# A change to a kernel

A Trainium2 kernel in raw Bass. Each change is traced through the code before it is run; then its result is given, and at the end why.

## The inputs

From the reference program:

~~~python
D_MODEL = 1024
BATCH = 1
SEQ = 256
DEPTH = 2
DEC_BATCH = 8
DEC_SEQ = 1
PAST_LEN = 2048
PAGE_SIZE = 128
N_MIX = 4
N_HEADS = 4
HEAD_DIM = 64
MIX_WIDTH = N_HEADS * HEAD_DIM
RWKV_W_RANK = 64
RWKV_A_RANK = 64
RWKV_G_RANK = 128
RWKV_COLS = 3 * MIX_WIDTH + RWKV_W_RANK + RWKV_A_RANK + RWKV_G_RANK
HGRN_COLS = 4 * MIX_WIDTH
RET_COLS = 4 * MIX_WIDTH
MLSTM_QK = 2 * MIX_WIDTH
MLSTM_COLS = 4 * MIX_WIDTH + 2 * N_HEADS
GATE_COLS = N_MIX * D_MODEL
IN_COLS = RWKV_COLS + HGRN_COLS + RET_COLS + MLSTM_COLS + GATE_COLS
MLSTM_CONV = 4
CHUNK = 64
RET_THETA = 10000.0
PEER_HEADS = 8
PEER_N_KEYS = 128
PEER_N_EXPERTS = PEER_N_KEYS * PEER_N_KEYS
PEER_TOPK = 16
PEER_QDIM = 128
PEER_QHALF = PEER_QDIM // 2
PEER_BLOCK = 256
NORM_EPS = 1e-6
RWKV_GN_EPS = 64e-5
HEAD_NORM_EPS = 1e-5
MASK_NEG = -1e30
LB_FLOOR = 1e-30
kernel_name = 'hybrid_rwkv7_hgrn2_retnet_mlstm_peer_step'
~~~

The reference program's inputs, by name, type and shape:

~~~text
x_prompt: float32 [1, 256, 1024]
x_sample: float32 [8, 1, 1024]
state_rwkv_shift: float32 [2, 8, 1024]
state_rwkv_S: float32 [2, 8, 4, 64, 64]
state_hgrn_S: float32 [2, 8, 4, 64, 64]
state_ret_S: float32 [2, 8, 4, 64, 64]
state_mlstm_conv: float32 [2, 8, 3, 512]
state_mlstm_C: float32 [2, 8, 4, 64, 64]
state_mlstm_n: float32 [2, 8, 4, 64]
state_mlstm_m: float32 [2, 8, 4]
ln1_g: float32 [2, 1024]
w_in: float32 [2, 1024, 8200]
rwkv_mu: float32 [2, 1024]
rwkv_w0: float32 [2, 256]
rwkv_w_up: float32 [2, 64, 256]
rwkv_a0: float32 [2, 256]
rwkv_a_up: float32 [2, 64, 256]
rwkv_g_up: float32 [2, 128, 256]
rwkv_k_k: float32 [2, 256]
rwkv_k_a: float32 [2, 256]
rwkv_r_k: float32 [2, 256]
rwkv_ln_g: float32 [2, 256]
rwkv_ln_b: float32 [2, 256]
hgrn_lb_logits: float32 [2, 256]
hgrn_norm_g: float32 [2, 256]
mlstm_conv_w: float32 [2, 4, 512]
mlstm_conv_b: float32 [2, 512]
mlstm_ig_b: float32 [2, 4]
mlstm_fg_b: float32 [2, 4]
mlstm_norm_g: float32 [2, 256]
w_branch: float32 [2, 4, 256, 1024]
w_out: float32 [2, 1024, 1024]
ln2_g: float32 [2, 1024]
peer_w_q: float32 [2, 1024, 1024]
peer_keys: float32 [2, 8, 2, 128, 64]
peer_u: float32 [2, 16384, 1024]
peer_v: float32 [2, 16384, 1024]
lnf_g: float32 [1024]
~~~

## The kernel

This version passes the check below. Parts that the changes do not touch are left out, as marked.

~~~python
from contextlib import ExitStack
import numpy as np
import concourse.bass as bass
from concourse import mybir
F32 = mybir.dt.float32
U32 = mybir.dt.uint32
ALU = mybir.AluOpType
ACT = mybir.ActivationFunctionType
AX_X = mybir.AxisListType.X
P = 128
D = 1024
KT = D // P
SEQ = 256
NS = 8
N = SEQ + NS
L = 2
# ... lines 17 to 19 left out
TT = SEQ // P
CH = 64
NCH = SEQ // CH
EXPERTS = 128 * 128
PH = 8
TOPK = 16
SLOTS = PH * TOPK
PAST = 2048
BLOCK = 2048
# ... lines 29 to 34 stand in the diff
GATES_AT = (3, 10, 2, 1)
VAR_BANKS = (0, 1, 4, 5, 6, 7, 0, 1)
BRANCH_BANKS = (0, 1, 4, 5)
BRANCH_SLOTS = (4, 0, 1, 2)
STRETCHES = (1, 3, 4, 5, 7, 8, 9, 11, 12, 13, 14, 16)
EXP_AT = (4, 13)
# ... lines 41 to 47 stand in the diff
PAR = dict(mu=(0, 8), w0=(8, 2), a0=(10, 2), kk=(12, 2), ka=(14, 2), rk=(16, 2), ln_g=(18, 2), ln_b=(20, 2),
           hg=(22, 2), mg=(24, 2), cw=(26, 16), cb=(42, 4), ln1=(46, 8), ln2=(54, 8), ig_b=(62, 1), fg_b=(63, 1))
NPAR = 64
NGLOB = 8 + 2 * L
V_F, V_K, V_Q, V_V, V_RW = 0, 3, 6, 9, 12
# ... lines 53 to 55 left out
def constants():
# ... lines 57 to 79 left out
    half = HD // 2
# ... lines 81 to 84 left out
    rot = np.zeros((P, P))
# ... lines 86 to 114 left out
    at, n = {}, 0
    for k, v in t.items():
        at[k] = (n, v.shape[1])
        n += v.shape[1]
    return np.concatenate([np.asarray(v, np.float32) for v in t.values()], 1).astype(np.float32), at, n
_, CONST_AT, NCONST = constants()
ARENA = 22352
def build(nc, A, O):
    with ExitStack() as ctx:
        def sb(name, shape, dt=F32):
            return ctx.enter_context(nc.sbuf_tensor(name, shape, dt))
        sems = {}
        def sem(name, per_layer=True):
            s = ctx.enter_context(nc.semaphore(name))
            if per_layer:
                sems[name] = s
            return s
        x = sb("x", [P, KT, N])
        const = sb("const", [P, NCONST])
# ... lines 134 to 144 left out
        m_old = sb("m_old", [4, NS])
        xn = sb("xn", [P, KT, N])
        ring = sb("ring", [P, 5, BLOCK])
# ... lines 148 to 156 left out
        ps = ctx.enter_context(nc.psum_tensor("ps", [P, 8, 512], F32))
        def C(name, n=None):
            a, w = CONST_AT[name]
            return const[:, a:a + (n or w)]
# ... lines 161 to 163 left out
        def carve(*shape, at=None, dt=F32):
            n = int(np.prod(shape))
            if at is None:
                at = top[0]
                top[0] += n
            assert at + n <= ARENA, (at, n)
            v = arena[:, at:at + n]
            if dt != F32:
                v = v.bitcast(dt)
            if len(shape) == 1:
                return v
            names = " ".join(f"d{i}" for i in range(len(shape)))
            return v.rearrange(f"p ({names}) -> p {names}", **{f"d{i}": s for i, s in enumerate(shape)})
# ... lines 177 to 186 left out
        loga, aa, kk, kn, kka, t1 = [carve(PR, N) for _ in range(6)]
# ... lines 188 to 195 left out
        xt = carve(8, P, at=RW * N + 8 * P)
        alt, kbt = carve(TT, 256), carve(TT, 256)
        vc = carve(NCH, 256)
        bv = carve(TT, 256, at=mix - 2 * PR * N)
# ... lines 200 to 212 left out
        rows = carve(10, N)
# ... lines 214 to 224 left out
        svt, svt2 = carve(PR, P), carve(PR, P)
# ... lines 226 to 229 left out
        po = carve(4, 2, HD)
        pn = carve(1)
        sa, sab = carve(HD), carve(HD)
        more_gates = carve(6, N)
        rs8 = carve(8, N, at=mix)
        fg8 = carve(8, N, at=mix + 8 * N)
        merged = carve(8, N, at=mix)
        used_up = [t for t in range(32) if t not in (HG + 6, HG + 7, RT + 6, RT + 7, ML + 6, ML + 7)]
        gates = [proj[:, t, :] for t in used_up] + [more_gates[:, t, :] for t in range(32 - len(used_up))]
        rstd = yy[:, 0, :]
        top[0] = 0
        xtok = carve(3, D)
        eidx = carve(TT, SLOTS)
        gate_w = carve(TT, SLOTS)
# ... lines 244 to 250 stand in the diff
        qpe = carve(PH, SEQ)
        qz = carve(PH, NS * PH)
        sc0 = carve(PH * 2, P)
        xrep = carve(KT, P)
# ... lines 255 to 261 stand in the diff
        v16 = carve(PH, 2, TOPK)
        i16 = carve(PH, 2, TOPK, dt=U32)
        i16f = carve(PH, 2, TOPK)
        t16 = carve(PH, TOPK)
        j16 = carve(PH, TOPK, dt=U32)
        ja, jb = carve(PH, TOPK, dt=U32), carve(PH, TOPK, dt=U32)
# ... lines 268 to 286 stand in the diff
        once = {name: sem(name, False) for name in ("sp_once", "pool_zero", "dve_lb", "act_lb")}
        def S(name):
            return once[name] if name in once else sems[name]
        w_full = [sem(f"w_full{j}", False) for j in range(5)]
        w_free = [sem(f"w_free{j}", False) for j in range(5)]
        bank_full = [sem(f"bank_full{j}", False) for j in range(8)]
        bank_free = [sem(f"bank_free{j}", False) for j in range(8)]
        value_full = [sem(f"value_full{j}", False) for j in range(VB)]
        out_done = sem("out_done")
# ... lines 296 to 307 stand in the diff
            steps = PE_STEPS if name.startswith("pe_") else ACT_STEPS
            return steps.index(name.split("_")[1]) + 1
        def take(e, s, n):
            e.wait_ge(s, n)
            e.sem_clear(s)
        class Own:
            def __init__(self, e, name):
                self.e, self.s, self.n = e, sem(name, False), 0
            def clear(self):
                self.e.sem_clear(self.s)
                self.n = 0
            def __call__(self, ins):
                ins.then_inc(self.s, 1)
                self.n += 1
                self.e.wait_ge(self.s, self.n)
# ... lines 323 to 330 stand in the diff
        def bc(ap, k, shape):
            return ap.unsqueeze(k).to_broadcast(shape)
        @block.sync
        def _(e):
            e.dma_start(x[:, :, :], A["x"]).then_inc(S("sp_once"), 16)
            e.dma_start(const[:, :], A["const"]).then_inc(S("sp_once"), 16)
            e.dma_start(glob[:, :], A["glob"]).then_inc(S("sp_once"), 16)
            with e.Fori(0, L) as l:
                def lay(name):
                    return A[name][bass.ds(l, 1)]
# ... lines 341 to 347 left out
                def block_of(j, n):
                    take(e, w_free[j], 1)
                    e.dma_start(ring[:, j, :], A["w"][bass.ds(n, 1)].rearrange("a p c -> p (a c)")).then_inc(w_full[j], 16)
                for j in range(4):
                    block_of(j, l * N_BLOCKS + j)
                e.wait_ge(S("act_step"), step("act_hv"))
# ... lines 354 to 358 left out
                def spread(u, v):
                    for q in range(2):
                        to = kv[q * HD:q * HD + HD, u % VB, :].rearrange("d (r t) -> d r t", r=PR)
                        e.dma_start(to, by_value[q, at1(v), :, :].to_broadcast([HD, PR, SEQ])).then_inc(value_full[u % VB], 16)
# ... lines 363 to 376 left out
                e.dma_start(O["p_hg"][bass.ds(l, 1)].rearrange("a p c -> p (a c)"), hfin[:, :, :].rearrange("p a b -> p (a b)")).then_inc(S("sp_hfin"), 16)
                e.wait_ge(S("dve_sbd"), NCH + 1)
                e.dma_start(O["p_rw"][bass.ds(l, 1)].rearrange("a p c -> p (a c)"), sbd[:, :, :].rearrange("p a b -> p (a b)")).then_inc(S("sp_rw"), 16)
# ... lines 380 to 384 left out
                e.wait_ge(S("act_step"), step("act_svt"))
                e.dma_start(O["scratch"][0:NGLA * NS, :], svt[0:NGLA * NS, :, :].rearrange("p a b -> p (a b)")).then_inc(S("sp_svw"), 16)
# ... lines 387 to 389 left out
                for n, v in enumerate((V_V, V_V + 1, V_V + 2, RW_V)):
                    src = O["scratch"][v * NS:(v + 1) * NS, :].rearrange("b (h c) -> (b h) c", c=HD)
                    e.dma_start(gvv[:, n, :], bc(src, 1, [32, 4, HD])).then_inc(S("sp_svr"), 16)
                e.wait_ge(S("dve_shift"), 1)
                e.dma_start(O["shift"][bass.ds(l, 1)].rearrange("a p c -> p (a c)"), out_shift[:, :, :].rearrange("p a b -> p (a b)")).then_inc(S("sp_out"), 16)
# ... lines 395 to 403 left out
                e.wait_ge(S("act_step"), step("act_conv"))
                e.wait_ge(S("dve_rows"), 1)
                for name, src in (("conv", out_conv[:, :, :, :].rearrange("p a b c -> p (a b c)")), ("m", out_m[:, :]),
                                  ("st", st[:, :, :, :].rearrange("p a b c -> p (a b c)")), ("st_n", st_n[:, :])):
                    e.dma_start(O[name][bass.ds(l, 1)].rearrange("a p c -> p (a c)"), src).then_inc(S("sp_out"), 16)
                e.wait_ge(S("dve_x"), KT)
                e.dma_start(keys[:, :, :].rearrange("p a b -> p (a b)"), lay("keys").rearrange("a p c -> p (a c)")).then_inc(S("sp_keys"), 16)
                e.wait_ge(S("dve_route"), 2)
                e.dma_start(O["scratch_i"][:, :], eidx_s[0:NS * PH, :]).then_inc(S("sp_sw"), 16)
                e.dma_start(O["scratch_g"][:, :], gate_s[0:NS * PH, :]).then_inc(S("sp_sw"), 16)
                e.wait_ge(S("sp_sw"), 32)
                e.dma_start(es, O["scratch_i"].rearrange("r (g j) -> (r g) j", j=8).bitcast(U32)).then_inc(S("sp_sr"), 16)
                e.dma_start(gs, O["scratch_g"].rearrange("r (g j) -> (r g) j", j=8)).then_inc(S("sp_sr"), 16)
# ... lines 417 to 430 left out
        def _(e):
            mm = e.matmul
            def bank(b, n=N, lo=0):
                return ps[:, b, lo:lo + n]
# ... lines 435 to 442 left out
            with e.Fori(0, L) as l:
                sum_squares(sqs, 1)
                e.wait_ge(S("dve_xn"), 1)
                def half_tile(t, half):
# ... lines 447 to 451 left out
                    for kt in range(4 * half, 4 * half + 4):
                        at = b * D + kt * P
# ... lines 454 to 459 left out
                nothing = C("zero", P)
# ... lines 461 to 471 left out
                def gate_tiles(n, banks=2):
                    for g in [next(gate) for _ in range(n)]:
# ... lines 474 to 477 left out
                        for kt in range(KT):
                            at = (g % 2) * D + kt * P
# ... lines 480 to 622 left out
                m.then_inc(S("pe_step"), 1)
# ... lines 624 to 636 left out
                m.then_inc(S("pe_step"), 1)
                e.wait_ge(S("act_step"), step("act_em"))
                causal(1, qr, kq, proj[:, ML + 4:ML + 6, :])
                e.wait_ge(S("dve_sv"), 1)
                e.wait_ge(S("act_step"), step("act_sv"))
# ... lines 642 to 644 left out
                m.then_inc(S("pe_step"), 1)
                gate_tiles(GATES_AT[0])
                e.wait_ge(S("dve_sa"), 1)
                mm(bank(7, HD), C("quads"), sa, start=True, stop=True).then_inc(S("pe_step"), 1)
# ... lines 649 to 652 left out
                mm(bank(5, 32, 128), pn.to_broadcast([P, P]), C("samples"), start=True, stop=True).then_inc(S("pe_step"), 1)
# ... lines 654 to 657 left out
                m.then_inc(S("pe_step"), 1)
                gate_tiles(GATES_AT[3])
                e.wait_ge(S("act_step"), step("act_ysq"))
                e.wait_ge(S("dve_yc"), 1)
                for t in range(8):
                    if t >= 6:
                        e.wait_ge(S("act_var"), t - 5)
                    mm(bank(VAR_BANKS[t]), C("headmean"), rs8[:, t, :], start=True, stop=True).then_inc(S("pe_var"), 1)
# ... lines 666 to 669 left out
                for o in range(KT):
# ... lines 671 to 673 left out
                    for m_, b in enumerate(BRANCH_BANKS):
                        take(e, bank_free[b], 1)
                        for k in range(2):
                            at = (o % 2) * D + (2 * m_ + k) * P
                            m = mm(bank(b), ring[:, j, at:at + P], yy[:, 2 * m_ + k, :], start=k == 0, stop=k == 1)
                        m.then_inc(bank_full[b], 1)
                e.wait_ge(S("dve_mg"), 1)
                def project(src, tag, done):
                    for o in range(KT):
# ... lines 683 to 687 left out
                        for kt in range(KT):
                            at = (o % 2) * D + kt * P
# ... lines 690 to 695 left out
                for o in range(KT + 1):
                    if o < KT:
# ... lines 698 to 701 left out
                        for kt in range(KT):
                            at = (o % 2) * D + kt * P
                            m = mm(bank(6 + o % 2), ring[:, o // 2, at:at + P], xn[:, kt, :], start=kt == 0, stop=kt == KT - 1)
                        m.then_inc(S("pe_wq"), 1)
                    if o:
                        h = o - 1
                        e.wait_ge(S("act_q"), 2 * o)
                        mm(bank(h // 2, 256, 256 * (h % 2)), qpe[:, h, 0:P], keys[:, h, :], start=True, stop=True).then_inc(S("pe_ps"), 1)
# ... lines 710 to 713 left out
                e.wait_ge(S("act_ps"), 5)
                for tt in range(3):
                    for g in range(2):
                        b = 2 + 2 * tt + g
                        for k in range(4):
                            kt = 4 * g + k
                            if tt < 2:
                                m = e.transpose(ps[:, b, k * P:k * P + P], xn[:, kt, tt * P:tt * P + P], C("ident"))
                            else:
                                m = mm(bank(b, P, k * P), xrep[:, kt, :], C("ident"), start=True, stop=True)
                m.then_inc(S("pe_step"), 1)
                e.wait_ge(S("act_step"), step("act_xt"))
# ... lines 726 to 738 stand in the diff
        def _(e):
            own = Own(e, "act_own")
            act = e.activation
            def bank(b, n=N, lo=0, p0=0, p1=P):
                return ps[p0:p1, b, lo:lo + n]
            def eps(i):
                a = CONST_AT["eps"][0]
                return const[:, a + i:a + i + 1]
            def root(k, to):
                e.wait_ge(S("pe_ss"), k)
                act(to, bank(0), ACT.Sqrt, bias=eps(0), scale=1.0 / D).then_inc(S("act_rt"), 1)
# ... lines 750 to 753 left out
            with e.Fori(0, L) as l:
# ... lines 755 to 758 left out
                def column_tile(t, dst):
                    b = t % 2
                    take(e, bank_full[b], 1)
                    act(dst, bank(b), ACT.Copy).then_inc(bank_free[b], 1)
# ... lines 763 to 769 left out
                with e.Fori(0, HD // 16) as i:
                    for u in range(16):
                        e.wait_ge(out_done, i * 16 + u + 1)
                        e.sem_inc(S("act_turn"), 1)
                        act(win[:, u % 4, :], const[:, bass.ds(CONST_AT["place"][0] + HD - 1 - i * 16 - u, P)], ACT.Copy).then_inc(win_full, 1)
# ... lines 775 to 783 left out
                def gate_tiles(n, banks=2):
                    for g in [next(gate) for _ in range(n)]:
                        b = banks + g % 2
                        take(e, bank_full[b], 1)
                        act(gates[g], bank(b), ACT.Sigmoid if g >= EARLY_GATES else ACT.Copy).then_inc(bank_free[b], 1)
# ... lines 789 to 793 left out
                e.wait_ge(S("pe_step"), step("pe_lr"))
# ... lines 795 to 797 left out
                for pr in range(PR):
                    act(gg[:, pr, :], bank(6 + pr), ACT.Copy).then_inc(S("act_wag"), 1)
# ... lines 800 to 802 left out
                e.wait_ge(S("pe_step"), step("pe_kk"))
# ... lines 804 to 807 left out
                e.wait_ge(S("dve_cum"), 1)
# ... lines 809 to 813 left out
                e.wait_ge(S("pe_step"), step("pe_tr"))
                e.wait_ge(S("pool_kz"), 1)
                for tt in range(TT):
                    src = bank(4, 256, 256 * tt)
# ... lines 818 to 823 left out
                e.wait_ge(S("pe_step"), step("pe_bv"))
                act(bv[:, :, :].rearrange("p a b -> p (a b)"), bank(2, 512), ACT.Copy).then_inc(S("act_step"), 1)
                for c in range(NCH):
                    e.wait_ge(S("pe_y"), c + 1)
                    act(yy[:, 0:2, c * CH:c * CH + CH], bank(5, 2 * CH).rearrange("p (a b) -> p a b", b=CH), ACT.Copy).then_inc(S("act_y"), 1)
                def causal(mixer):
# ... lines 830 to 832 left out
                    act(ktok[:, :, :].rearrange("p a b -> p (a b)"), bank(5, 512), ACT.Copy).then_inc(S("act_cv"), 1)
# ... lines 834 to 842 left out
                    act(sfin[:, :, :].rearrange("p a b -> p (a b)"), bank(6, 256), ACT.Copy).then_inc(S("act_co"), 1)
                    e.wait_ge(S("act_co"), mixer + 1)
                    e.dma_start(O["p_ret" if not mixer else "p_ml"][bass.ds(l, 1)].rearrange("a p c -> p (a c)"), sfin[:, :, :].rearrange("p a b -> p (a b)")).then_inc(S("sp_dfin"), 16)
                    if mixer:
                        e.dma_start(O["p_n"][bass.ds(l, 1)].rearrange("a p c -> p (a c)"), nfin).then_inc(S("sp_dfin"), 16)
                causal(0)
                e.wait_ge(S("pe_step"), step("pe_if"))
                act(rows[0:4, 0, :], ps[0:4, 2, 0:N], ACT.Identity, bias=V("ig_b")[0:4, :])
                act(rows[0:4, 1, :], ps[0:4, 3, 0:N], ACT.Identity, bias=V("fg_b")[0:4, :]).then_inc(S("act_step"), 1)
                e.wait_ge(S("dve_r1"), 1)
                own(act(rows[0:4, 3, :], rows[0:4, 2, :], ACT.Exp, scale=-1.0))
                act(rows[0:4, 3, :], rows[0:4, 3, :], ACT.Ln, bias=const[0:4, CONST_AT["eps"][0] + 3:CONST_AT["eps"][0] + 4]).then_inc(S("act_step"), 1)
# ... lines 855 to 857 left out
                e.wait_ge(S("dve_cv"), 1)
                for t in range(4):
                    dst, src = (qr, kq)[t // 2][:, t % 2, :], cv[:, t, :]
                    act(dst[:, 0:SEQ], src[:, 0:SEQ], ACT.Silu, bias=V("cb", t))
                    act(dst[:, SEQ:N], src[:, SEQ:288].rearrange("p (b j) -> p b j", j=4)[:, :, 3], ACT.Silu, bias=V("cb", t)).then_inc(S("act_silu"), 1)
# ... lines 863 to 867 left out
                e.wait_ge(S("pe_step"), step("pe_rows"))
# ... lines 869 to 872 left out
                e.wait_ge(S("dve_dt"), 1)
# ... lines 874 to 878 left out
                act(sv[:, :, V_V + 2, :], proj[:, ML + 4:ML + 6, SEQ:N], ACT.Copy).then_inc(S("act_step"), 1)
                e.wait_ge(S("pe_step"), step("pe_svt"))
                act(svt[0:NGLA * NS, :, :].rearrange("p a b -> p (a b)"), bank(5, 256, p1=NGLA * NS), ACT.Copy)
                act(svt2[0:(NVEC - NGLA) * NS, :, :].rearrange("p a b -> p (a b)"), bank(6, 256, p1=(NVEC - NGLA) * NS), ACT.Copy).then_inc(S("act_step"), 1)
# ... lines 883 to 902 left out
                for o in range(KT + 1):
                    if o < KT:
                        e.wait_ge(S("pe_wq"), o + 1)
                        act(qpe[:, o, :], bank(6 + o % 2, SEQ), ACT.Copy).then_inc(S("act_q"), 1)
                        own_cols = qz[:, o, :].rearrange("p (b h) -> p b h", h=PH)[:, :, o]
                        act(own_cols, bank(6 + o % 2, NS, SEQ), ACT.Copy).then_inc(S("act_q"), 1)
                        if o % 2:
                            e.sem_inc(w_free[o // 2], 1)
                    if o and o % 2 == 0:
                        b = o // 2 - 1
                        e.wait_ge(S("pe_ps"), o)
                        act(sc0[:, 4 * b:4 * b + 4, :].rearrange("p a b -> p (a b)"), bank(b, 512), ACT.Copy).then_inc(S("act_ps"), 1)
                e.wait_ge(S("pe_ps"), PH + 1)
                act(sc_s[0:NS * PH, :, :].rearrange("p a b -> p (a b)"), ps[0:NS * PH, 4, 0:256], ACT.Copy).then_inc(S("act_ps"), 1)
                e.wait_ge(S("pe_step"), step("pe_xt"))
                for tt in range(3):
                    for g in range(2):
                        i = act(xtok[:, tt, g * 512:g * 512 + 512], bank(2 + 2 * tt + g, 512), ACT.Copy)
                i.then_inc(S("act_step"), 1)
                e.wait_ge(S("pe_ps"), PH + 2)
                for b in range(4):
                    a = act(sc1[:, 4 * b:4 * b + 4, :].rearrange("p a b -> p (a b)"), bank(b, 512), ACT.Copy)
                a.then_inc(S("act_ps"), 1)
                def numerators(n, p1=P, nh=PH):
# ... lines 927 to 947 stand in the diff
        def _(e):
            own = Own(e, "pool_own")
            tt_ = e.tensor_tensor
            for t in (keyz, vpad, upad):
                n = len(t.shape) - 1
                names = " ".join(f"d{i}" for i in range(n))
                idx = tuple(slice(None) for _ in t.shape)
# ... lines 955 to 963 stand in the diff
                    for q in range(2):
                        h = slice(HD * q, HD * q + HD)
                        i = e.tensor_copy(keyz[h, n, q, :, :], src[h, :, :])
                    return i
                e.wait_ge(S("dve_hg"), 1)
                with e.Fori(0, HD // 4) as i:
                    own.clear()
# ... lines 971 to 977 left out
                e.wait_ge(S("dve_kr"), 1)
# ... lines 979 to 1006 left out
                own(tt_(big2, over_v(RW_KKA), bc(sab, 1, [P, 16, HD]), ALU.mult))
                own(tt_(rw, rw, big2, ALU.add))
                own(tt_(big2, over_v(RW_K), bc(gvv[:, 3, :], 1, [P, 16, HD]), ALU.mult))
                own(tt_(rw, rw, big2, ALU.add))
                own(tt_(big2, rw, over_v(RW_R), ALU.mult))
# ... lines 1012 to 1039 stand in the diff
            own = Own(e, "dve_own")
            tt_, ts, stt = e.tensor_tensor, e.tensor_scalar, e.scalar_tensor_tensor
            def bank(b, n=N, lo=0, p0=0, p1=P):
                return ps[p0:p1, b, lo:lo + n]
            def squares(sq_):
                tt_(sq_[:, :, :], x[:, :, :], x[:, :, :], ALU.mult).then_inc(S("dve_sq"), 1)
            def norm(k, gain):
                e.wait_ge(S("act_rt"), k)
                own(e.reciprocal(rstd, rstd))
                for kt in range(KT):
# ... lines 1050 to 1057 left out
            tt_(la, lg, bc(small[:, 0:2], 1, [P, L, PR]), ALU.subtract).then_inc(S("dve_lb"), 1)
# ... lines 1059 to 1065 left out
            with e.Fori(0, L) as l:
# ... lines 1067 to 1073 left out
                e.wait_ge(S("act_step"), step("act_hg"))
# ... lines 1075 to 1085 left out
                e.sem_inc(S("dve_hg"), 1)
# ... lines 1087 to 1102 left out
                e.wait_ge(S("act_step"), step("act_proj"))
# ... lines 1104 to 1118 left out
                tt_(t1, kk, kk, ALU.mult).then_inc(S("dve_kk2"), 1)
                e.wait_ge(S("act_step"), step("act_kk"))
# ... lines 1121 to 1135 left out
                tt_(kb, al, loga[:, :, 0:SEQ], ALU.subtract).then_inc(S("dve_cum"), 1)
# ... lines 1137 to 1140 left out
                e.wait_ge(S("act_step"), step("act_e"))
# ... lines 1142 to 1145 left out
                tt_(kb, kn[:, :, 0:SEQ], e_n, ALU.mult).then_inc(S("dve_kr"), 1)
# ... lines 1147 to 1159 left out
                e.tensor_copy(xt, ident8).then_inc(S("dve_inv"), 1)
# ... lines 1161 to 1176 left out
                for c in range(NCH):
# ... lines 1178 to 1185 left out
                    for pr in range(PR):
                        at = c * CH + CH - 1
# ... lines 1188 to 1228 left out
                for j in range(4):
                    for t in range(4):
                        w = V("cw", 4 * t + j)
                        src = cpad[:, t, j:j + 288]
# ... lines 1233 to 1256 left out
                for h in range(H):
                    src = bank(h // 2, SEQ, SEQ * (h % 2))
# ... lines 1259 to 1261 left out
                e.sem_inc(S("dve_dt"), 1)
# ... lines 1263 to 1293 left out
                e.wait_ge(S("pe_step"), step("pe_mean"))
# ... lines 1295 to 1299 left out
                e.wait_ge(S("act_step"), step("act_og"))
# ... lines 1301 to 1327 left out
                e.sem_inc(S("dve_mg"), 1)
# ... lines 1329 to 1333 left out
                e.wait_ge(S("dve_x"), KT)
# ... lines 1335 to 1354 left out
                def routing(n, p1, nh, scores_, to_idx, to_gate, ready):
                    cut = lambda t: t[0:p1, 0:nh]
                    v, ix, ixf, t_, j_ = cut(v16), cut(i16), cut(i16f), cut(t16), cut(j16)
                    vl, il = (t.rearrange("p a b c -> p (a b) c") for t in (v, ix))
                    def keys_of(lists, ready):
                        if ready:
                            e.wait_ge(S("act_ps"), ready)
# ... lines 1362 to 1383 left out
                    def finish():
# ... lines 1385 to 1390 left out
                        own(stt(cut(e1), cut(e1), 128.0, cut(e2), ALU.mult, ALU.add))
                        own(ts(to_idx.bitcast(U32), cut(e1).rearrange("p a b -> p (a b)"), layer_off[0:p1, 0:1], None, ALU.add))
# ... lines 1393 to 1395 left out
                        own(tt_(to_gate.rearrange("p (b c) -> p b c", c=TOPK), t_, bc(tsum[0:p1, 0:nh], 2, [p1, nh, TOPK]), ALU.mult))
                        e.sem_inc(S("dve_route"), 1)
                    if nh == 1:
                        return [lambda: (keys_of(range(2), ready(0)), candidates(range(1))), lambda: (weigh(), finish())]
                    return ([lambda g=g: keys_of(range(4 * g, 4 * g + 4), ready(g)) for g in range(4)]
# ... lines 1401 to 1481 stand in the diff
    import concourse.bacc as bacc
    from concourse.bass_utils import run_bass_kernel_spmd
    a = {k: np.asarray(v) for k, v in inputs.items()}
    def chan(z):
        z = np.moveaxis(z, -1, 0)
        return np.moveaxis(z.reshape((z.shape[0] // P, P) + z.shape[1:]), 1, 0)
    def per_layer(f):
        return np.stack([f(l) for l in range(L)])
    vec = lambda name: (lambda l: chan(a[name][l]).reshape(P, -1))
    tokens = np.concatenate([a["x_prompt"].reshape(SEQ, D), a["x_sample"].reshape(NS, D)])
# ... lines 1492 to 1527 left out
    w_gates = a["w_in"][:, :, 3 * D + 768:3 * D + 776]
    feed = dict(
        x=chan(tokens).reshape(P, -1), const=constants()[0],
        glob=np.concatenate([chan(a["lnf_g"]).reshape(P, -1), chan(a["hgrn_lb_logits"]).transpose(0, 2, 1).reshape(P, -1)], 1),
        par=per_layer(params), wa_up=np.concatenate([a["rwkv_w_up"], a["rwkv_a_up"]], 1), g_up=a["rwkv_g_up"],
        w_if=w_gates.reshape(L, KT, P, 8).transpose(0, 2, 1, 3).reshape(L, P, -1),
        st=per_layer(state),
        st_n=a["state_mlstm_n"].reshape(L, P, 16),
        st_shift=per_layer(lambda l: chan(a["state_rwkv_shift"][l]).reshape(P, -1)),
# ... lines 1537 to 1543 stand in the diff
    O["scratch"] = nc.dram_tensor("scratch", [NVEC * NS, 256], F32, kind="Internal").ap()
    O["scratch_v"] = nc.dram_tensor("scratch_v", [PR, P, SEQ], F32, kind="Internal").ap()
    O["scratch_i"] = nc.dram_tensor("scratch_i", [NS * PH, TOPK], F32, kind="Internal").ap()
    O["scratch_g"] = nc.dram_tensor("scratch_g", [NS * PH, TOPK], F32, kind="Internal").ap()
    A["x"] = A["x"].rearrange("p (a b) -> p a b", b=N)
    O["y"] = O["y"].rearrange("p (a b) -> p a b", b=N)
    build(nc, A, O)
    feed = {f"in_{k}": np.ascontiguousarray(feed[k]).reshape(INS[k]) for k in INS}
# ... lines 1552 to 1568 left out
~~~

## The check

Each version is built for the chip and then run in the instruction-level simulator with its race detector on. The run must end, and the outputs must be finite and agree with the reference within bounds. A version can fail by a data race, a semaphore race, a deadlock, NaN or inf, wrong values, a read of memory that it has not written, or a refusal by the build. The simulator fills memory that was never written with NaN and refuses most reads of bytes that still belong to an earlier tile.

## Change 1, to the kernel above

~~~diff
--- before.py
+++ after.py
@@ -29,6 +29,7 @@
 N_IN, N_MIXED = 32, 16
 N_BLOCKS = N_IN + 4 + 4 + 4
 VB = 8
+GR, SL = 4, 2
 HALF_AFTER = (0, 1, 2, 4, 5, 6, 8, 9, 10, 12, 13, 14)
 EARLY_GATES = 8
 RWKV_GATES = 4
@@ -41,7 +42,7 @@
 TILE_AFTER = HALF_AFTER[1::2]
 ATT = SEQ + P
 BIG = 3.0e38
-PE_STEPS = ("lr", "kk", "rk", "tr", "bv", "rot", "if", "rows", "svt", "sa", "po", "mean", "xt", "acc")
+PE_STEPS = ("lr", "kk", "rk", "tr", "bv", "rot", "if", "rows", "svt", "sa", "po", "mean", "xt")
 NORM_EPS, RWKV_EPS, HEAD_EPS = 1e-6, 64e-5, 1e-5
 HG, RW, RT, ML = 0, 8, 16, 24
 ACT_STEPS = ("hv", "hg", "proj", "lr", "kk", "e", "sv0", "vpad", "bv", "r0", "r2", "conv", "em", "dt", "sv", "svt", "og", "ysq", "xt")
@@ -244,7 +245,7 @@
         eidx_s, gate_s = carve(TOPK), carve(TOPK)
         es, gs = carve(8, dt=U32), carve(8)
         sc_s = carve(2, P)
-        urows = carve(8, D)
+        low_rows = carve(4, 2 * D)
         peer0 = top[0]
         top[0] -= 8 * D
         keys = carve(PH, 256)
@@ -255,7 +256,6 @@
         assert top[0] <= peer0
         top[0] = peer0
         sc1 = carve(PH * 2, P)
-        acc1 = [carve(D, at=peer0 + k * D) for k in range(2)]
         sc2 = carve(PH * 2, P)
         cand = carve(PH, TOPK, TOPK)
         oh = carve(PH, TOPK, TOPK, at=top[0] - PH * TOPK * TOPK)
@@ -268,19 +268,19 @@
         jaf, jbf = carve(PH, TOPK), carve(PH, TOPK)
         e1, e2 = carve(PH, TOPK), carve(PH, TOPK)
         tsum = carve(PH)
-        hid, hge, wgt = [carve(2, 4) for _ in range(3)]
-        ixu = carve(2, 4, dt=U32)
-        ixv = carve(2, 4, dt=U32)
-        acc = [carve(D)] + acc1
+        hid, hge = [carve(GR, SL) for _ in range(2)]
+        ix = carve(GR, SL, dt=U32)
+        dg = carve(GR * SL, P)
         assert top[0] <= ARENA
-        vrows = ring[:, 0:4, :].rearrange("p a (b c) -> p (a b) c", b=2)
+        def row(k):
+            return low_rows[:, k, :] if k < 4 else ring[:, k - 4, :]
         for name in (
                 "act_co act_cv act_ps act_q act_rt act_silu act_step act_top act_turn act_var act_wa act_wag act_y "
-                "dve_acc dve_att dve_cm dve_cum dve_cv dve_dt dve_hg dve_inv dve_kk2 dve_kr dve_kw dve_mg dve_pm "
+                "dve_att dve_cm dve_cum dve_cv dve_dt dve_hg dve_inv dve_kk2 dve_kr dve_kw dve_mg dve_pm "
                 "dve_po dve_qk dve_qz dve_r dve_r1 dve_rk dve_route dve_rows dve_sa dve_sbd dve_shift dve_sq dve_sv "
                 "dve_top dve_u dve_x dve_xn dve_xs dve_yc dve_yn dve_yy "
                 "pe_cf pe_cm pe_co pe_ctr pe_hg pe_ks pe_p pe_ps pe_s pe_sc pe_ss pe_y pe_step pe_t pe_u pe_var pe_wo "
-                "pe_wq "
+                "pe_wq pe_acc pe_xa act_acc "
                 "pool_gla pool_hf pool_kz pool_rw pool_sa pool_st pool_turn "
                 "sp_dfin sp_hfin sp_keys sp_out sp_par sp_rw sp_sr sp_svr sp_svw sp_sw sp_vw ").split():
             sem(name)
@@ -296,12 +296,11 @@
         win_full = sem("win_full")
         ss_full = sem("ss_full")
         qs_full = sem("qs_full")
-        u_full = [sem(f"u_full{j}", False) for j in range(2)]
-        v_full = [sem(f"v_full{j}", False) for j in range(2)]
-        u_free = [sem(f"u_free{j}", False) for j in range(2)]
-        v_free = [sem(f"v_free{j}", False) for j in range(2)]
-        hid_full = [sem(f"hid_full{j}", False) for j in range(2)]
-        hid_gelu = [sem(f"hid_gelu{j}", False) for j in range(2)]
+        row_full = [sem(f"row_full{j}", False) for j in range(GR)]
+        row_free = [sem(f"row_free{j}", False) for j in range(GR)]
+        hid_full = [sem(f"hid_full{j}", False) for j in range(GR)]
+        hid_gelu = [sem(f"hid_gelu{j}", False) for j in range(GR)]
+        dg_full = [sem(f"dg_full{j}", False) for j in range(GR)]
         arrive = sem("arrive", False)
         go = {e: sem(f"go_{e}", False) for e in ("pe", "act", "dve", "pool")}
         def step(name):
@@ -323,8 +322,6 @@
         def layer_end(e, name):
             e.sem_inc(arrive, 1)
             take(e, go[name], 1)
-        GROUPS = 2 * SEQ // P * 16 // 2
-        assert GROUPS == 32
         block = ctx.enter_context(nc.Block())
         def at1(v):
             return slice(v, v + 1) if isinstance(v, int) else bass.ds(v, 1)
@@ -726,13 +723,43 @@
                 for h in range(PH):
                     m = mm(bank(h // 2, 256, 256 * (h % 2)), qpe[:, h, P:SEQ], keys[:, h, :], start=True, stop=True)
                 m.then_inc(S("pe_ps"), 1)
-                e.wait_ge(S("dve_acc"), 1)
+                def weighted(g, tt):
+                    take(e, dg_full[g], 1)
+                    for j in range(SL):
+                        k = SL * g + j
+                        for half in range(2):
+                            m = mm(bank(2 * tt + half, 512), dg[:, k, :], row(k)[:, D + 512 * half:D + 512 * half + 512],
+                                   start=False, stop=False, skip_group_check=True)
+                    m.then_inc(row_free[g], 1)
+                def open_sum(tt):
+                    for half in range(2):
+                        mm(bank(2 * tt + half, 512), nothing, const[:, 0:512], start=True, stop=False)
+                def close_sum(tt):
+                    for half in range(2):
+                        m = mm(bank(2 * tt + half, 512), nothing, const[:, 0:512], start=False, stop=True)
+                    m.then_inc(S("pe_acc"), 1)
+                def turned(tt, banks):
+                    e.wait_ge(S("act_acc"), tt + 1)
+                    for kt in range(KT):
+                        m = e.transpose(ps[:, banks + kt // 4, (kt % 4) * P:(kt % 4) * P + P], xtok[:, tt, kt * P:kt * P + P], C("ident"))
+                    m.then_inc(S("pe_xa"), 1)
+                e.wait_ge(S("act_ps"), 6)
                 for tt in range(TT):
-                    for kt in range(KT):
-                        e.transpose(ps[:, 2 * tt + kt // 4, (kt % 4) * P:(kt % 4) * P + P], acc[tt][:, kt * P:kt * P + P], C("ident"))
+                    open_sum(tt)
+                    with e.Fori(0, 16) as _i:
+                        for g in range(GR):
+                            weighted(g, tt)
+                    close_sum(tt)
+                turned(0, 6)
+                open_sum(2)
+                for g in range(GR):
+                    weighted(g, 2)
+                close_sum(2)
+                turned(1, 0)
+                e.wait_ge(S("act_acc"), 3)
                 for kt in range(KT):
-                    m = mm(bank(4, NS, NS * kt), acc[2][:, kt * P:kt * P + P], C("group"), start=True, stop=True)
-                m.then_inc(S("pe_step"), 1)
+                    m = mm(bank(2, NS, NS * kt), xtok[:, 2, kt * P:kt * P + P], C("group"), start=True, stop=True)
+                m.then_inc(S("pe_xa"), 1)
                 layer_end(e, "pe")
             sum_squares(sqs, 1)
         @block.scalar
@@ -927,21 +954,30 @@
                     e.wait_ge(S("dve_top"), n)
                     act(t16[0:p1, 0:nh, :], t16[0:p1, 0:nh, :], ACT.Exp).then_inc(S("act_top"), 1)
                 numerators(1)
-                def gelu(h):
-                    take(e, hid_full[h], 1)
-                    act(hge[:, h, :], hid[:, h, :], ACT.Gelu).then_inc(hid_gelu[h], 1)
+                def gelu(g):
+                    take(e, hid_full[g], 1)
+                    act(hge[:, g, :], hid[:, g, :], ACT.Gelu).then_inc(hid_gelu[g], 1)
                 def gelus(lo, hi):
                     with e.Fori(lo, hi) as _i:
-                        gelu(0)
-                        gelu(1)
+                        for g in range(GR):
+                            gelu(g)
+                def sums_out(tt):
+                    e.wait_ge(S("pe_acc"), tt + 1)
+                    for half in range(2):
+                        m = act(xtok[:, tt, 512 * half:512 * half + 512], bank(2 * tt + half, 512), ACT.Copy)
+                    m.then_inc(S("act_acc"), 1)
                 gelus(0, EXP_AT[0])
                 numerators(2, NS * PH, 1)
                 gelus(EXP_AT[0], EXP_AT[1])
                 numerators(3)
                 gelus(EXP_AT[1], 16)
-                gelus(0, 16)
-                gelu(0)
-                gelu(1)
+                gelus(0, 1)
+                sums_out(0)
+                gelus(1, 16)
+                for g in range(GR):
+                    gelu(g)
+                sums_out(1)
+                sums_out(2)
                 layer_end(e, "act")
             root(1, rstd)
         @block.gpsimd
@@ -955,9 +991,8 @@
                 i = e.memset(t[idx].rearrange(f"p {names} -> p ({names})"), 0.0)
                 i.then_inc(S("pool_zero"), 1)
             e.wait_ge(S("pool_zero"), 3)
-            for j in range(2):
-                e.sem_inc(u_free[j], 1)
-                e.sem_inc(v_free[j], 1)
+            for g in range(GR):
+                e.sem_inc(row_free[g], 1)
             with e.Fori(0, L) as l:
                 own.clear()
                 def by_head(n, src):
@@ -1012,28 +1047,23 @@
                 e.sem_inc(S("pool_st"), 1)
                 e.sem_inc(S("pool_rw"), 1)
                 e.wait_ge(S("act_ps"), 6)
-                u_rows = A["peer_u"]
-                v_rows = A["peer_v"]
                 own.clear()
-                def fetch(h, src, table, rows_, ix, full, free):
-                    take(e, free[h], 1)
-                    own(e.tensor_copy(ix[:, h, :], src))
-                    for j in range(4):
-                        e.indirect_dma_start(out=rows_[:, 4 * h + j, :], out_offset=None, in_=table,
-                                             in_offset=bass.IndirectOffsetOnAxis(ap=ix[:, h, j:j + 1], axis=0)).then_inc(full[h], 16)
+                def fetch(g, src):
+                    take(e, row_free[g], 1)
+                    own(e.tensor_copy(ix[:, g, :], src))
+                    for j in range(SL):
+                        e.indirect_dma_start(out=row(SL * g + j), out_offset=None, in_=A["uv"],
+                                             in_offset=bass.IndirectOffsetOnAxis(ap=ix[:, g, j:j + 1], axis=0)).then_inc(row_full[g], 16)
                 for tt in range(TT):
                     e.wait_ge(S("dve_route"), 3 if tt else 1)
                     with e.Fori(0, 16) as i:
                         own.clear()
-                        for h in range(2):
-                            src = eidx[:, tt, bass.ds(i * 8 + 4 * h, 4)].bitcast(U32)
-                            fetch(h, src, u_rows, urows, ixu, u_full, u_free)
-                            fetch(h, src, v_rows, vrows, ixv, v_full, v_free)
+                        for g in range(GR):
+                            fetch(g, eidx[:, tt, bass.ds(i * 8 + SL * g, SL)].bitcast(U32))
                     own.clear()
                 e.wait_ge(S("sp_sr"), 32)
-                for h in range(2):
-                    fetch(h, es[:, 4 * h:4 * h + 4], u_rows, urows, ixu, u_full, u_free)
-                    fetch(h, es[:, 4 * h:4 * h + 4], v_rows, vrows, ixv, v_full, v_free)
+                for g in range(GR):
+                    fetch(g, es[:, SL * g:SL * g + SL])
                 layer_end(e, "pool")
         @block.vector
         def _(e):
@@ -1401,81 +1431,67 @@
                             + [lambda: candidates(range(4)), lambda: candidates(range(4, 8)), weigh, finish])
                 for part in routing(1, P, PH, sc0, eidx[:, 0, :], gate_w[:, 0, :], lambda g: g + 1):
                     part()
-                own(e.memset(acc[0], 0.0))
-                def dots(h, tt, nth):
-                    e.wait_ge(u_full[h], nth * 64)
-                    for j in range(4):
-                        i = stt(urows[:, 4 * h + j, :], urows[:, 4 * h + j, :], 1.0, xtok[:, tt, :], ALU.mult, ALU.mult, accum_out=hid[:, h, j:j + 1])
-                    own(i)
-                    e.sem_inc(u_free[h], 1)
-                    e.sem_inc(hid_full[h], 1)
-                def weights(h, gates_):
-                    take(e, hid_gelu[h], 1)
-                    own(tt_(wgt[:, h, :], hge[:, h, :], gates_, ALU.mult))
-                def sums(h, tt, nth):
-                    e.wait_ge(v_full[h], nth * 64)
-                    for j in range(4):
-                        own(stt(acc[tt], vrows[:, 4 * h + j, :], wgt[:, h, j:j + 1], acc[tt], ALU.mult, ALU.add))
-                    e.sem_inc(v_free[h], 1)
-                per = GROUPS + 1
+                def dots(g, tt, nth):
+                    e.wait_ge(row_full[g], nth * (16 * SL))
+                    for j in range(SL):
+                        u = row(SL * g + j)[:, 0:D]
+                        i = stt(u, u, 1.0, xtok[:, tt, :], ALU.mult, ALU.mult, accum_out=hid[:, g, j:j + 1])
+                    i.then_inc(hid_full[g], 1)
+                def diagonals(g, gate_of):
+                    take(e, hid_gelu[g], 1)
+                    for j in range(SL):
+                        i = ts(dg[:, SL * g + j, :], C("ident"), hge[:, g, j:j + 1], gate_of(j), ALU.mult, ALU.mult)
+                    i.then_inc(dg_full[g], 1)
                 for tt in range(TT):
-                    nth = lambda i: l * per + (tt * 16 + 1) + i
-                    gw = lambda i, h: gate_w[:, tt, bass.ds(i * 8 + 4 * h, 4)]
-                    own.clear()
-                    dots(0, tt, nth(0))
-                    dots(1, tt, nth(0))
-                    weights(0, gate_w[:, tt, 0:4])
-                    sums(0, tt, nth(0))
-                    def experts(i):
-                        own.clear()
-                        dots(0, tt, nth(i))
-                        weights(1, gw(i - 1, 1))
-                        sums(1, tt, nth(i - 1))
-                        dots(1, tt, nth(i))
-                        weights(0, gw(i, 0))
-                        sums(0, tt, nth(i))
+                    def before(i, g):
+                        return lambda j: gate_w[:, tt, at1(i * 8 + SL * g + j)]
+                    def experts(i, first=False):
+                        for g in range(GR):
+                            dots(g, tt, l * (2 * TT * 8 + 1) + tt * 16 + 1 + i)
+                            if g:
+                                diagonals(g - 1, before(i, g - 1))
+                            elif not first:
+                                diagonals(GR - 1, before(i - 1, GR - 1))
                     parts, ends = [], (1, 16)
                     if tt == 0:
                         parts = (routing(2, NS * PH, 1, sc_s, eidx_s[0:NS * PH, :], gate_s[0:NS * PH, :], lambda g: 5)
                                  + routing(3, P, PH, sc1, eidx[:, 1, :], gate_w[:, 1, :], lambda g: 6))
                         ends = STRETCHES
                         assert len(parts) == len(ends) - 2
+                    experts(0, True)
                     for k, (lo, hi) in enumerate(zip(ends, ends[1:])):
                         if hi - lo > 1:
                             with e.Fori(lo, hi) as i:
                                 experts(i)
                         else:
                             experts(lo)
-                        own.clear()
                         if k < len(parts):
+                            own.clear()
                             parts[k]()
                             if k == len(parts) - 1:
-                                own(e.memset(acc[1], 0.0))
-                                own(e.memset(acc[2], 0.0))
                                 own(ts(layer_off[:, :], layer_off[:, :], float(EXPERTS), None, ALU.add))
-                    weights(1, gate_w[:, tt, 124:128])
-                    sums(1, tt, nth(15))
-                last = (l + 1) * per
+                    diagonals(GR - 1, before(15, GR - 1))
                 e.wait_ge(S("sp_sr"), 32)
-                dots(0, 2, last)
-                dots(1, 2, last)
-                for h in range(2):
-                    weights(h, gs[:, 4 * h:4 * h + 4])
-                    sums(h, 2, last)
-                e.sem_inc(S("dve_acc"), 1)
-                e.wait_ge(S("pe_step"), step("pe_acc"))
+                for g in range(GR):
+                    dots(g, 2, (l + 1) * (2 * TT * 8 + 1))
+                    if g:
+                        diagonals(g - 1, lambda j: gs[:, SL * (g - 1) + j:SL * (g - 1) + j + 1])
+                diagonals(GR - 1, lambda j: gs[:, SL * (GR - 1) + j:SL * (GR - 1) + j + 1])
+                own.clear()
                 for tt in range(TT):
+                    e.wait_ge(S("pe_xa"), tt + 1)
                     for g in range(2):
                         d = x[:, 4 * g:4 * g + 4, tt * P:tt * P + P]
-                        tt_(d, d, bank(2 * tt + g, 512).rearrange("p (a b) -> p a b", b=P), ALU.add)
-                own(tt_(x[:, :, SEQ:N], x[:, :, SEQ:N], bank(4, NS * KT).rearrange("p (a b) -> p a b", b=NS), ALU.add))
+                        tt_(d, d, bank((6, 0)[tt] + g, 512).rearrange("p (a b) -> p a b", b=P), ALU.add)
+                e.wait_ge(S("pe_xa"), 3)
+                own(tt_(x[:, :, SEQ:N], x[:, :, SEQ:N], bank(2, NS * KT).rearrange("p (a b) -> p a b", b=NS), ALU.add))
                 layer_end(e, "dve")
             own.clear()
             squares(sqs)
             norm(1, lambda kt: glob[:, kt:kt + 1])
 INS = dict(x=[P, KT * N], const=[P, NCONST], glob=[P, NGLOB], par=[L, P, NPAR], wa_up=[L, P, 256], g_up=[L, P, 256],
            w_if=[L, P, KT * 8], st=[L, P, 4 * 16 * HD], st_n=[L, P, 16], st_shift=[L, P, 8 * NS], st_conv=[L, P, 4 * NS * 3],
-           m_old=[L, 4, NS], keys=[L, P, PH * 256], w=[L * N_BLOCKS, P, BLOCK], peer_u=[L * EXPERTS, D], peer_v=[L * EXPERTS, D])
+           m_old=[L, 4, NS], keys=[L, P, PH * 256], w=[L * N_BLOCKS, P, BLOCK], uv=[L * EXPERTS, 2 * D])
 OUTS = dict(y=[P, KT * N], shift=[L, P, 8 * (NS + 1)], conv=[L, P, 4 * (NS + 1) * 3], m=[L, 4, NS + 1], st=[L, P, 4 * 16 * HD],
             st_n=[L, P, 16], p_rw=[L, P, 2 * P], p_ret=[L, P, 2 * P], p_ml=[L, P, 2 * P], p_n=[L, P, PR], p_hg=[L, P, HD * PR])
 def kernel(**inputs):
@@ -1537,7 +1553,7 @@
         st_conv=per_layer(lambda l: chan(a["state_mlstm_conv"][l]).reshape(P, -1)),
         m_old=a["state_mlstm_m"].transpose(0, 2, 1),
         keys=per_layer(keyblocks), w=np.concatenate([blocks(l) for l in range(L)]),
-        peer_u=a["peer_u"].reshape(L * EXPERTS, D), peer_v=a["peer_v"].reshape(L * EXPERTS, D))
+        uv=np.concatenate([a["peer_u"].reshape(L * EXPERTS, D), a["peer_v"].reshape(L * EXPERTS, D)], 1))
     nc = bacc.Bacc("TRN2", target_bir_lowering=False, num_devices=1)
     A = {k: nc.dram_tensor(f"in_{k}", INS[k], F32, kind="ExternalInput").ap() for k in INS}
     O = {k: nc.dram_tensor(f"out_{k}", OUTS[k], F32, kind="ExternalOutput").ap() for k in OUTS}
~~~

### Trace

**1. The diff in order.**
- `GR, SL = 4, 2` are new, and `acc` leaves the end of `PE_STEPS`.
- `urows [8,D]` becomes `low_rows [4,2D]`. `acc1`, `acc`, `wgt`, `ixu` and `ixv` go. `hid` and `hge` are reshaped; `ix` and `dg [8,128]` come. `row(k)` spans `low_rows` and `ring[:,0:4]`.
- Semaphores: `dve_acc` and six pairs go; `pe_acc`, `pe_xa`, `act_acc` and five sets of four come.
- PE: the weighted sum is now diagonal matmuls into banks 0/1, 2/3, 4/5, then transposes into 6/7 and 0/1, and the sample result goes to bank 2.
- ACT: `gelu` for four groups, plus `sums_out` into `xtok`.
- Pool: one gather per row from `uv`.
- DVE: `dots` and `diagonals`, then additions to `x`.
- Host: `uv` is concatenated on axis 1.

**2. Space and names.** `low_rows` is 4·2048 = 8192 words, as `urows` was, so `peer0` is unchanged. The tail was 24 + 16 + 1024 = 1064 words and is now 8 + 8 + 8 + 1024 = 1048, so it shrinks. The ring block is 2048 words = 2D, which fits one row. The named per-layer list holds 85 semaphores; with the printed sets the total is 155, and of the 256 on the core some are reserved.

**3. Do the first gathers overwrite live data?** The area below `peer0` also holds `keys`, `qpe`, `qz`, `sc0` and `xrep`. Pool waits `act_ps` 6, which follows `pe_ps` PH+2, the last use of `keys` and `qpe`. It then waits `dve_route` 1, so `sc0` has been consumed. Ring slots 0..3 were last read by the `pe_wq` matmuls, earlier in the same chain. `xtok` is also ready, because ACT writes it before the sixth `act_ps`.

**4. Row counts.** Each fetch adds 2·16 = 32 to `row_full[g]`. The wait is `nth*32`. For l=0, tt=0, `nth` is 1 at trip 0, 8 at trip 7 and 16 at trip 15. tt=1 gives 17 to 32, and the samples give 33. For l=1 the first is 34 and the last 66. Pool makes 33 fetches per group and layer, so the numbers match. Can the two DMAs on one semaphore mislead the wait? The full total is awaited, and the next trip's pair is not issued before `row_free[g]`.

**5. Group g, trip i to i+1.** DVE order is dots(0,i), diag(3,i-1), dots(1,i), diag(0,i), dots(2,i), diag(1,i), dots(3,i), diag(2,i), then dots(0,i+1), diag(3,i).
- `hid[g]`: ACT's read ends before `hid_gelu[g]`, which diag(g,i) takes before dots(g,i+1). For g=3, diag(3,i) still stands before dots(3,i+1).
- `hge[g]`: ACT rewrites it after `hid_full[g]` from dots(g,i+1), which is behind diag(g,i).
- `dg[g]`: PE's last matmul increments `row_free[g]`; Pool then gathers, `row_full` rises, and only then come dots(g,i+1) and the next diagonal.
- Rows: PE reads columns D..2D after `dg_full`, which follows DVE's wait for the DMA. The new gather waits for PE. Matmuls complete in program order, so an increment on the last covers the group.
- `ix[g]` is rewritten only after the DMA reading it has completed, through the same chain.

**6. Can two increments meet one take?** `hid_full`, `hid_gelu`, `dg_full` and `row_free` alternate strictly around the ring in step 5. Each `sem_clear` precedes the instruction whose effect permits the next increment. Pool seeds each `row_free` with 1; after 33 takes and 33 PE increments it stands at 1 for the next layer.

**7. Removed `own` waits on DVE.** Is there now a same-engine read after write with nothing between? `dots` writes `hid`, read only by ACT. `diagonals` reads `hge` from ACT, the constant identity and gates finished under `own`; sample gates come after `sp_sr` 32. `dg` is read only by PE. The expert loops hold no `own` call, so clearing only before each part and before the final addition keeps the count consistent.

**8. Routing interleaved with gelu.** The parts number 2 + 4 + 2 + 2 = 10, and `STRETCHES` gives 11 ranges. `parts[1]` follows experts 0..3; ACT's `gelus(0,4)` needs dots(3,3), already issued, then reaches `numerators(2)`. `parts[8]` follows trip 12, matching `gelus(4,13)`. The left-behind diag(3) holds up neither. The body of `weigh` is left out, but its place relative to the dots matches the calls.

**9. tt boundary.** diag(3,15) uses gate column 15·8+6+j = 126, 127 and comes before tt=1. PE thus finishes tt=0 and posts `pe_acc` 1. ACT does trip 0 of tt=1 first; that needs only rows already freed by PE. Then `sums_out(0)` writes `xtok[:,0]`; every tt=0 dot lies behind the closing matmul's chain. PE asks for `act_acc` 1 only after tt=1, so no cycle forms.

**10. Banks.** PE waits `act_ps` 6, so 0..3 are drained of `sc1`; 2..7 were drained at `act_xt`. Banks 0/1 are read by ACT while PE fills 2/3. `turned(0, 6)` uses 6/7. Sample sums use 4/5 while ACT may read 2/3. `turned(1, 0)` needs `act_acc` 2, past ACT's read of 0/1. The final matmuls write bank 2 after `act_acc` 3. DVE reads 6/7, 0/1 and 2 behind `pe_xa` 1, 2, 3. No pair of engines meets in a bank.

**11. Accumulation.** `open_sum` multiplies zero weights with `start=True` across all 512 columns and all 128 partitions, so data is zero and the bits are set. Weighted matmuls use `start=False` and add, and `close_sum` adds zero. The bits are cleared per bank, and no other start enters 0/1 between open and close; likewise 2/3 and 4/5. In the last step, starts at disjoint columns of bank 2 clear bits only, and none accumulates.

**12. Values.** `dg` is diag(gelu·gate), so `dg.T @ v` scales each token's row. `uv` holds u in columns 0:D and v in D:2D, as `row(k)[:, 0:D]` and `row(k)[:, D + ...]` read them. dots overwrites only u. Transposition and the `group` product follow the old layout with `xtok` in place of `acc`.

**13. Operands.** `ts` takes two fp32 [P,1] scalars, legal with a shared dtype. One has a register offset inside loops; the Trainium skill does not say whether the builder accepts that for a scalar. `const[:, 0:512]` needs NCONST ≥ 512; the identity, headmean, quads, zero and place tables printed by use make at least that. `skip_group_check` appears in no other printed line.

**14. Layer end.** DVE waits `pe_xa` 3 and its own last addition, covering PE and ACT work. The new per-layer names are in `sems`; the clearing lines are left out.

**15. Weighing.** No fault followed. The riskiest new access is PE's read of `dg` and the v half against the next writes; `m.then_inc(row_free[g], 1)` with `take(e, row_free[g], 1)` closes it. What remains is acceptance of the dynamic scalar and the group flags. The forecast is a pass.

Verdict before the run: it passes the check (chance of passing: 81 in 100).

### Result

The version passed the check. It also gave the right result on a Trainium2 chip.

## Why change 1 passed

A near version deadlocked:

~~~text
DeadlockException: Deadlock detected!
simulate(): machine quiescent with 5 timeline(s) still parked — deadlock:
  The program has branches, so an instruction said to be still to come may never run.
  Core 0: PL is stuck at I-3366 (DMACopy, kernel.py:1055): it waits for descriptor-ring space: Sem228 is 0 and must be >= 448.
  Core 0: DVE is stuck at I-5317 (ISA, kernel.py:311): row_full0 (Sem227) is 16 and must be >= 32. PL I-3363 (DMACopy, kernel.py:1055) adds 16 on each pass of its loop, and PL is stuck in that loop at I-3366; 5 more instructions would add to it.
[cut]
~~~

From that version to this one:

~~~diff
--- before.py
+++ after.py
@@ -1432,6 +1432,6 @@
                 for part in routing(1, P, PH, sc0, eidx[:, 0, :], gate_w[:, 0, :], lambda g: g + 1):
                     part()
-                def dots(g, tt):
-                    take(e, row_full[g], 16 * SL)
+                def dots(g, tt, nth):
+                    e.wait_ge(row_full[g], nth * (16 * SL))
                     for j in range(SL):
                         u = row(SL * g + j)[:, 0:D]
@@ -1448,5 +1448,5 @@
                     def experts(i, first=False):
                         for g in range(GR):
-                            dots(g, tt)
+                            dots(g, tt, l * (2 * TT * 8 + 1) + tt * 16 + 1 + i)
                             if g:
                                 diagonals(g - 1, before(i, g - 1))
@@ -1474,5 +1474,5 @@
                 e.wait_ge(S("sp_sr"), 32)
                 for g in range(GR):
-                    dots(g, 2)
+                    dots(g, 2, (l + 1) * (2 * TT * 8 + 1))
                     if g:
                         diagonals(g - 1, lambda j: gs[:, SL * (g - 1) + j:SL * (g - 1) + j + 1])
~~~

The easiest place to break was how DVE consumes the gather semaphores. This version uses `e.wait_ge(row_full[g], nth * (16 * SL))`, so `row_full[g]` only rises: 32 per fetch, 33 fetches a layer, waits from 32 up to 66·32 = 2112. The name is created outside the per-layer list.

The near version used `take(e, row_full[g], 16 * SL)`, and `take` ends in `e.sem_clear(s)`. Its message shows Pool stuck at DMACopy I-3366, waiting for descriptor-ring space: Sem228 is 0 and must be >= 448. That is 28 completions of 16, or 14 fetches of two gathers. Sem228 is likely `row_full[1]`, created right after `row_full0` (Sem227). A semaphore set back after each 32 cannot reach 448, so Pool stops. DVE then waits for 32 on `row_full0`, which holds 16 because the second gather of that pair is likely the stuck one.

The deciding rule comes from the message: Pool's ring-space wait reads a running completion total, so a consumer may not clear it with `sem_clear` alone while such a wait can still come. The code before the change also used running totals (`nth * 64`). The near version on a chip: not run.

The trace in hindsight. The forecast was right. Step 4 decided it: its counts recompute as 32 for each fetch, and `nth` from 1 to 33, then 34 to 66. It checked only DVE's side, however; no step asked what else reads `row_full[g]`, so Pool's wait for descriptor-ring space, the near version's failure, was never considered. Step 6 covered the four handshakes that are cleared and did not say why `row_full` is left uncleared. The result settles step 13's doubts: the scalar at a register offset and `skip_group_check` are accepted. Step 8 rested partly on the left-out body of `weigh`, and step 14 on left-out clearing lines.

To carry over. When a change alters how gathers issued from Pool are awaited, check whether the consumer clears their completion semaphore: the wait for descriptor-ring space can need its running total, so count waits upward instead.
